# A change to a kernel

A Trainium2 kernel in raw Bass. Each change is traced through the code before it is run; then its result is given, and at the end why.

## The inputs

From the reference program:

~~~python
D_MODEL = 1024
BATCH = 1
SEQ = 256
DEPTH = 1
CHUNK = 64
Q_BLOCK = 128
EPS = 1e-6
D_ATTN = D_MODEL // 2
HEAD_DIM = 64
N_HEADS = D_ATTN // HEAD_DIM
N_IDX_HEADS = 4
IDX_DIM = 64
TOPK_MAX = 256
D_POOL = D_MODEL // 2
POOL_WINDOWS = (2, 4, 8, 16)
N_POOL_GROUPS = len(POOL_WINDOWS)
POOL_GROUP_DIM = D_POOL // N_POOL_GROUPS
N_BRANCH = 2
N_EXPERTS = 32
TOP_K_EXPERTS = 4
D_EXPERT = D_MODEL
SWIGLU_LIMIT = 7.0
SWIGLU_ALPHA = 1.702
_WIDTHS = (D_ATTN, D_ATTN, D_ATTN, N_IDX_HEADS * IDX_DIM, IDX_DIM, N_IDX_HEADS, D_POOL, N_BRANCH * D_MODEL)
D_IN_PROJ = sum(_WIDTHS)
SPLIT_OFFSETS = tuple(int(v) for v in np.cumsum(_WIDTHS)[:-1])
kernel_name = "hybrid_dsa_pool_moe_block"
_drawn_inputs = setup_inputs
def setup_inputs(seed: int = 0) -> dict:
    key = jax.random.key(seed)
    ks = jax.random.split(key, 20)
    f32 = jnp.float32
    nrm = lambda k, shape, s: jax.random.normal(k, shape, f32) * s
    return {
        "x": nrm(ks[0], (BATCH, SEQ, D_MODEL), 1.0),
        "attn_norm_g": 1.0 + nrm(ks[1], (DEPTH, D_MODEL), 0.05),
        "w_in": nrm(ks[2], (DEPTH, D_MODEL, D_IN_PROJ), D_MODEL ** -0.5),
        "q_norm_g": 1.0 + nrm(ks[3], (DEPTH, HEAD_DIM), 0.05),
        "k_norm_g": 1.0 + nrm(ks[4], (DEPTH, HEAD_DIM), 0.05),
        "pool_w": nrm(ks[5], (DEPTH, N_POOL_GROUPS, POOL_GROUP_DIM, POOL_GROUP_DIM), POOL_GROUP_DIM ** -0.5),
        "pool_b": nrm(ks[6], (DEPTH, D_POOL), 0.02),
        "pool_scale": 1.0 + nrm(ks[7], (DEPTH, D_POOL), 0.05),
        "w_branch_attn": nrm(ks[8], (DEPTH, D_ATTN, D_MODEL), D_ATTN ** -0.5),
        "w_branch_pool": nrm(ks[9], (DEPTH, D_POOL, D_MODEL), D_POOL ** -0.5),
        "w_out": nrm(ks[10], (DEPTH, D_MODEL, D_MODEL), D_MODEL ** -0.5),
        "ffn_norm_g": 1.0 + nrm(ks[11], (DEPTH, D_MODEL), 0.05),
        "router_w": nrm(ks[12], (DEPTH, D_MODEL, N_EXPERTS), D_MODEL ** -0.5),
        "router_b": nrm(ks[13], (DEPTH, N_EXPERTS), 0.01),
        "expert_w1": nrm(ks[14], (DEPTH, N_EXPERTS, D_MODEL, 2 * D_EXPERT), D_MODEL ** -0.5),
        "expert_b1": nrm(ks[15], (DEPTH, N_EXPERTS, 2 * D_EXPERT), 0.02),
        "expert_w2": nrm(ks[16], (DEPTH, N_EXPERTS, D_EXPERT, D_MODEL), D_EXPERT ** -0.5),
        "expert_b2": nrm(ks[17], (DEPTH, N_EXPERTS, D_MODEL), 0.02),
    }
def setup_inputs(seed=0):
    import zlib
    import numpy as np
    out = dict(_drawn_inputs(seed))
    spreads = {}
    factors = {'q_norm_g': 4.13, 'k_norm_g': 3.072, 'expert_b1': 5.503, 'expert_b2': 6.362}
    for name, (base, spread) in spreads.items():
        noise = np.random.default_rng([zlib.crc32(name.encode()), seed]).standard_normal(out[name].shape)
        drawn = base * np.exp(spread * noise) if base else spread * noise
        out[name] = __import__('jax').numpy.asarray(drawn.astype(out[name].dtype))
    for name, factor in factors.items():
        out[name] = (out[name] * factor).astype(out[name].dtype)
    return out
~~~

## The kernel

This version passes the check below. Parts that the changes do not touch are left out, as marked.

~~~python
from contextlib import ExitStack
import concourse.bass as bass
from concourse import mybir
F32 = mybir.dt.float32
I32 = mybir.dt.int32
ALU = mybir.AluOpType
ACT = mybir.ActivationFunctionType
AX_X = mybir.AxisListType.X
P = 128
BANK = 512
EPS = 1e-6
CHUNK = 64
TOPK_MAX = 256
POOL_WINDOWS = (2, 4, 8, 16)
SWIGLU_LIMIT = 7.0
SWIGLU_ALPHA = 1.702
TOP_EXPERTS = 4
NOT_SELECTED = -1.0e30
INADMISSIBLE = -1.0e38
TAKEN = -3.0e38
SLOTS = 64
FIRST_SLOTS = 64
def block_kernel(nc, x, attn_norm_g, w_in, q_norm_g, k_norm_g, pool_w, pool_b, pool_scale,
                 w_branch_attn, w_branch_pool, w_out, ffn_norm_g, router_w, router_b,
                 expert_w1, expert_b1, expert_w2, expert_b2, out):
    _, T, D = x.shape
    HD = q_norm_g.shape[1]
    DA = w_branch_attn.shape[1]
    H = DA // HD
    G = len(POOL_WINDOWS)
    E = router_w.shape[2]
    FE = expert_w2.shape[2]
    IH, ID = 4, 64
    TT = T // P
    KD = D // P
    KA = DA // P
    TOPK = min(TOPK_MAX, T // 4)
    KEYS = [P * (tt + 1) for tt in range(TT)]
    KEY_AT = [0, KEYS[0]]
    KEYS_ALL = sum(KEYS)
    COL_IQ = 3 * DA
    COL_IK = COL_IQ + IH * ID
    COL_IW = COL_IK + ID
    COL_U = COL_IW + IH
    COL_G = COL_U + DA
    W_IDX = COL_U - COL_IQ
# ... lines 47 to 49 left out
    B_WA, B_WP, B_WO = B_G0 + 4, B_G0 + 5, B_G0 + 6
    N_BLOCKS = B_WO + 2
    POSITIONS = 6
    RING = 10
    CHUNK_N = 4096
    W1_ROWS, W2_ROWS = CHUNK_N // (2 * FE), CHUNK_N // D
    W1_CHUNKS, W2_CHUNKS = KD // W1_ROWS, KD // W2_ROWS
    CHUNKS = E * (W1_CHUNKS + W2_CHUNKS)
    SLOT_ORDER = (1, 9, 2, 3, 4, 6, 7, 8, 5, 0)
    with ExitStack() as ctx:
        def sb(name, shape, dt=F32):
            return ctx.enter_context(nc.sbuf_tensor(name, shape, dt))
        def sem(name):
            return ctx.enter_context(nc.semaphore(name))
        ring = sb("ring", [P, RING, CHUNK_N])
        S0 = POSITIONS
        def scratch(slot, at, size):
            flat = ring[:, :, :].rearrange("p s n -> p (s n)")
            base = S0 * CHUNK_N + slot * 2048 + at
            return flat[:, base:base + size]
# ... lines 70 to 95 left out
        hTe, act_e, gate_e, sig_e, lin_e, actT_e = (work[:, i] for i in range(6))
        out_e, rows_e = work[:, 6], work[:, 7]
# ... lines 98 to 100 left out
        putT = sb("putT", [P, TT * P])
# ... lines 102 to 104 left out
        ident = sb("ident", [P, P])
        ones = sb("ones", [P, P])
        before = sb("before", [P, P])
        slot_id = sb("slot_id", [P, 2 * SLOTS])
# ... lines 109 to 137 left out
        bank = [ctx.enter_context(nc.psum_tensor(f"bank{i}", [P, BANK], F32)) for i in range(8)]
        acc = bank[0:4]
        ps_gate, ps_lin, ps_out, ps_gather = bank[4:8]
        x_in = [sem(f"x_in{i}") for i in range(TT)]
        small_in = sem("small_in")
        block_in = [sem(f"block_in{i}") for i in range(N_BLOCKS)]
        b2_in = sem("b2_in")
        chunk_in = [sem(f"chunk_in{i}") for i in range(RING)]
        TAIL = ((0, 2), (2, 3), (3, 4))
        tail_in = [sem(f"tail_in{i}") for i in range(len(TAIL))]
        chunk_used = sem("chunk_used")
        names = """gain_in consts inv_ok ident_ok vec_row_ok vec_ps vec_ok x_rms x_norm xT_ps hT_dve hT_act
            idx_ps iw_ps idx_sb iw_sb k_ps q_ps kq_sq kq_ss kq_rms kq_norm dots_ps relu_ok mask_ok v_ps v_sb kT_ps kT_sb qT_ps qT_sb logit_ps masked negmax prob_ok uT_ps uT_sb
            gate_ps gate_sb probT_ps probT_sb attn_ps attn_ok attnT_ps attnT_sb diff_ok
            pooled_ps pooled_sb branch_ps merge_ok mergedT_ps mergedT_sb out_ps x1_ok x1_rms
            x1T_ps x1T_act x1T_dve rw_ok logits2_ps rt_top rt_exp rt_ok weight_ok logits2_read weightT_ps weightT_sb first_pick place_ps
            place_ok most_ok result_dve result_act stored bias_ok""".split()
        s = {n: sem(n) for n in names}
        dve_step, act_step, pool_step = sem("dve_step"), sem("act_step"), sem("pool_step")
        pick_ok, gathered, hTe_ok, gemm1, gate_ok, sig_ok, half_ok, glu_ok = (
            sem(n) for n in "pick_ok gathered hTe_ok gemm1 gate_ok sig_ok half_ok glu_ok".split())
        put_ok, put_ps, put_sb, actT_ps, actT_sb, gemm2, out_ok, lin_ok, rows_ok, rowsT_ps, scattered = (
            sem(n) for n in "put_ok put_ps put_sb actT_ps actT_sb gemm2 out_ok lin_ok rows_ok rowsT_ps scattered".split())
        acc_done = sem("acc_done")
        f_w, f_pick, f_ps, f_hT, f_g1, f_gate, f_sig, f_lin, f_half, f_glu, f_actT, f_actTs, f_g2, f_out, f_ids, f_rows, f_rowsT = (
            sem("f_" + n) for n in "w pick ps hT g1 gate sig lin half glu actT actTs g2 out ids rows rowsT".split())
        block = ctx.enter_context(nc.Block())
        class Chain:
            def __init__(self, eng, step):
                self.eng, self.step, self.n = eng, step, 0
            def link(self, ins):
                self.n += 1
                ins.then_inc(self.step, 1)
                self.eng.wait_ge(self.step, self.n)
        def at_block(i):
            return ring[:, i % POSITIONS, :]
        def block_w(i, width, rows=KD):
            return at_block(i)[:, 0:rows * width].rearrange("p (k n) -> p k n", k=rows)
        def heads(ap):
            return ap.rearrange("p (h d) -> p h d", h=H)
        def logit_ps(tt, h):
            if tt == 0:
                return bank[4 + h % 2][:, (h // 2) * P:(h // 2 + 1) * P]
            return bank[(2 if h % 2 == 0 else 0) + h // 4][:, (h // 2 % 2) * T:(h // 2 % 2 + 1) * T]
        def prob(tt, h):
            return probs[:, h, KEY_AT[tt]:KEY_AT[tt] + KEYS[tt]]
        PROB_JOBS = [[(0, 4 * j + i, 0) for i in range(4)] for j in range(2)] + [
            [(1, 2 * j + i // 2, i % 2) for i in range(4)] for j in range(4)]
        PROB_AT = {u: BANK * j + P * i for j, job in enumerate(PROB_JOBS) for i, u in enumerate(job)}
        GATE_BANK = [2, 3, 4, 5]
        def w1_chunk(e, c):
            return c if e == 0 else W1_CHUNKS + (e - 1) * (W1_CHUNKS + W2_CHUNKS) + c
        def w2_chunk(e, c):
            return (e + 1) * (W1_CHUNKS + W2_CHUNKS) + (W1_CHUNKS - W2_CHUNKS if e < E - 1 else -W2_CHUNKS) + c
        W1_LAST = [w1_chunk(e, W1_CHUNKS - 1) for e in range(E)]
        W2_LAST = [w2_chunk(e, W2_CHUNKS - 1) for e in range(E)]
        def chunk_slot(n):
            return ring[:, SLOT_ORDER[n % RING], :]
        def chunk_landed(n):
            return chunk_in[n % RING], 16 * (n // RING + 1)
        def w1_dram(e, c):
            rows = W1_ROWS * P
            return expert_w1[0][bass.ds(e, 1), c * rows:(c + 1) * rows, :].rearrange("a (p k) n -> p (a k n)", p=P)
        def w2_dram(e, c):
            rows = W2_ROWS * P
            return expert_w2[0][bass.ds(e, 1), c * rows:(c + 1) * rows, :].rearrange("a (p k) n -> p (a k n)", p=P)
        def every(ap, step, j):
            at = j // step * step * P
            return ap[:, at:at + step * P].rearrange("p (n k) -> p k n", k=step)[:, j % step, :]
        PASSES = -(-(T - FIRST_SLOTS) // SLOTS)
        PASS_DMAS = W1_CHUNKS + W2_CHUNKS
        def gather(pe, tt):
            for half in range(2):
                mm = pe.matmul(ps_gather[SLOTS * half:SLOTS * (half + 1), :], pick[:, tt, :],
                               xn[:, tt, half * BANK:(half + 1) * BANK], start=(tt == 0), stop=(tt == TT - 1))
            return mm
        def gather_first(pe, tt):
            for k in range(KD):
                at = (k % 4) * P + (k // 4) * SLOTS
                mm = pe.matmul(ps_gather[:, at:at + SLOTS], every(xn[:, tt, :], W1_ROWS, k), pick[:, tt, :],
                               start=(tt == 0 and k == 0), stop=(tt == TT - 1), skip_group_check=True)
            return mm
        def transpose_rows(pe):
            for j in range(4):
                mm = pe.transpose(ps_gather[:, j * P:(j + 1) * P], every(rows_e, W1_ROWS, j), ident[:, :])
            return mm
        def transpose_put(pe, dst=ps_out):
            for tt in range(TT):
                mm = pe.transpose(dst[:, tt * P:(tt + 1) * P], put[:, tt, :], ident[:, :])
            return mm
        def up_bias(pe, first=True):
            for q in range(4):
                dst = (ps_gate, ps_lin)[q // 2][SLOTS * (q % 2):SLOTS * (q % 2 + 1), :]
                rows = slice(E * q, E * (q + 1))
                mm = pe.matmul(dst, bias_pick[rows, :], b1_rows[rows, :], start=first, stop=not first, skip_group_check=True)
            return mm
        def up(pe, w, c, bias_first=True):
            for a in range(W1_ROWS):
                k = c * W1_ROWS + a
                at = (k % 4) * P + (k // 4) * SLOTS
                for q in range(4):
                    dst = (ps_gate, ps_lin)[q // 2][SLOTS * (q % 2):SLOTS * (q % 2 + 1), :]
                    col = a * 2 * FE + q * BANK
                    mm = pe.matmul(dst, hTe[:, at:at + SLOTS], w[:, col:col + BANK],
                                   start=(k == 0 and not bias_first), stop=(k == KD - 1 and bias_first), skip_group_check=True)
            return mm
        def transpose_act(pe):
            for j in range(4):
                mm = pe.transpose(ps_gate[:, j * P:(j + 1) * P], every(act_e, W2_ROWS, j), ident[:, :])
            return mm
        def down(pe, w, c, rows=range(W2_ROWS)):
            for a in rows:
                k = c * W2_ROWS + a
                at = (k % 4) * P + (k // 4) * SLOTS
                for half in range(2):
                    col = a * D + half * BANK
                    mm = pe.matmul(ps_out[SLOTS * half:SLOTS * (half + 1), :], actT_e[:, at:at + SLOTS],
                                   w[:, col:col + BANK], start=(k == 0), stop=(k == KD - 1))
            return mm
        def scatter(pe, done=None):
            for tt in range(TT):
                for half in range(2):
                    rows = halves(half)
                    mm = pe.matmul(acc[2 * tt + half][:, :], putT[rows, tt * P:(tt + 1) * P], out_e[rows, :],
                                   start=False, stop=True, skip_group_check=True)
                    if done is not None:
                        mm.then_inc(done, 1)
            return mm
        def build_pick(ids, e):
            for tt in range(TT):
                last = nc.vector.tensor_scalar(pick[:, tt, :], ids[:, 0:SLOTS], place[:, tt, bass.ds(e, 1)], None, ALU.is_equal)
            return last
        def build_put(ids, e):
            for tt in range(TT):
                last = nc.vector.tensor_scalar(put[:, tt, :], ids[:, :], place[:, tt, bass.ds(e, 1)],
                                               weight[:, tt, bass.ds(e, 1)], ALU.is_equal, ALU.mult)
            return last
        def build_bias_pick(e):
            return nc.vector.tensor_copy(bias_pick[:, :], mod_e[:, bass.ds(e, 1)].to_broadcast([P, SLOTS]))
        def rowsT_out():
            gain = vecs[:, V_G2:V_G2 + KD].rearrange("p (h j a) -> p j h a", h=2, a=1).to_broadcast([P, 4, 2, SLOTS])
            return nc.vector.tensor_tensor(hTe.rearrange("p (j h n) -> p j h n", j=4, h=2),
                                           ps_gather[:, :].rearrange("p (j h n) -> p j h n", j=4, h=2), gain, ALU.mult)
        def halves(parity):
            return slice(SLOTS * parity, SLOTS * (parity + 1))
        @block.sync
        def _(sp):
            for tt in range(TT):
                sp.dma_start(xs[:, tt, :], x[0, tt * P:(tt + 1) * P, :]).then_inc(x_in[tt], 16)
            def used(i):
                done, n = {B_IDX: (s["idx_ps"], 2), B_K: (s["k_ps"], TT), B_Q: (s["q_ps"], TT), B_V: (s["v_ps"], TT),
                           B_U: (s["uT_ps"], 2), B_WA: (s["branch_ps"], 2 * TT), B_WP: (s["branch_ps"], 2 * TT),
                           B_WO: (s["out_ps"], 2 * TT + 1)}.get(i, (s["gate_ps"], TT * (i - B_G0 + 1)))
                sp.wait_ge(done, n)
# ... lines 292 to 307 left out
            def load_w1(e, c):
                n = w1_chunk(e, c)
                sp.dma_start(chunk_slot(n), w1_dram(e, c)).then_inc(chunk_in[n % RING], 16)
            def load_w2(e, c):
                n = w2_chunk(e, c)
                sp.dma_start(chunk_slot(n), w2_dram(e, c)).then_inc(chunk_in[n % RING], 16)
# ... lines 314 to 323 left out
            for c in (0, 1):
                load_w1(1, c)
            sp.wait_ge(s["mergedT_ps"], 2 * TT)
            for c in (2, 3):
                load_w1(1, c)
            used(B_WO)
            for c in range(W2_CHUNKS):
                load_w2(0, c)
            def slot_free(n):
                if n in W1_LAST:
                    sp.wait_ge(gemm1, W1_LAST.index(n) + 1)
                elif n in W2_LAST:
                    sp.wait_ge(gemm2, W2_LAST.index(n) + 1)
                else:
                    sp.wait_ge(chunk_used, n + 1 - sum(last < n for last in W1_LAST + W2_LAST))
            for e in range(1, E):
                if e < E - 1:
                    for c in range(W1_CHUNKS):
                        slot_free(w1_chunk(e + 1, c) - RING)
                        load_w1(e + 1, c)
                for c in range(W2_CHUNKS):
                    slot_free(w2_chunk(e, c) - RING)
                    if (e, c) != (E - 1, W2_CHUNKS - 1):
                        load_w2(e, c)
                        continue
                    n, src = w2_chunk(e, c), w2_dram(e, c)
                    for i, (a, b) in enumerate(TAIL):
                        sp.dma_start(chunk_slot(n)[:, a * D:b * D], src[:, a * D:b * D]).then_inc(tail_in[i], 16)
            sp.wait_ge(s["most_ok"], 1)
            most_reg = sp.value_load(most_i[0:1, 0:1], min_val=0, max_val=T)
            with sp.If(most_reg > FIRST_SLOTS):
                with sp.Fori(0, PASSES) as r:
                    with sp.Fori(0, E) as e:
                        sp.wait_ge(acc_done, (r * E + e) * (2 * TT) + 2 * TT)
                        for c in range(W1_CHUNKS):
                            sp.dma_start(ring[:, c, :], w1_dram(e, c)).then_inc(f_w, 16)
                        for c in range(W2_CHUNKS):
                            sp.dma_start(ring[:, W1_CHUNKS + c, :], w2_dram(e, c)).then_inc(f_w, 16)
            for j in range(2 * TT):
                tt, cols = j // 2, slice((j % 2) * BANK, (j % 2 + 1) * BANK)
                sp.wait_ge((s["result_dve"], s["result_act"])[j % 2], tt + 1)
                sp.dma_start(out[0, tt * P:(tt + 1) * P, cols], xs[:, tt, cols]).then_inc(s["stored"], 16)
            sp.wait_ge(s["stored"], 16 * 2 * TT)
        @block.gpsimd
# ... lines 368 to 396 left out
        def _(act):
# ... lines 398 to 434 left out
            def square_heads(n, src):
                if n:
                    act.wait_ge(s["kq_ss"], n)
                nc.scalar.activation(squares, src, ACT.Square).then_inc(s["kq_sq"], 1)
                act.wait_ge(s["kq_ss"], n + 1)
                nc.scalar.activation(head_ss[:, n, :], head_ss[:, n, :], ACT.Sqrt, bias=eps[:, 0:1],
                                     scale=1.0 / HD).then_inc(s["kq_rms"], 1)
# ... lines 442 to 467 left out
            def sigmoid(c, tt):
                n = TT * c + tt
                act.wait_ge(s["gate_ps"], n + 1)
                nc.scalar.activation(gates[:, tt, c * BANK:(c + 1) * BANK], bank[GATE_BANK[n % 4]][:, :],
                                     ACT.Sigmoid).then_inc(s["gate_sb"], 1)
            def probT_out(j):
                act.wait_ge(s["probT_ps"], j + 1)
                nc.scalar.copy(probsT[:, j * BANK:(j + 1) * BANK], bank[6 + j % 2][:, :]).then_inc(s["probT_sb"], 1)
# ... lines 476 to 501 left out
            def square_sum(tt, at, n, dst):
                chain.link(nc.scalar.activation(hTe[:, 0:n], xs[:, tt, at:at + n], ACT.Square, accum_out=dst))
# ... lines 504 to 519 left out
            act.wait_ge(s["x1T_ps"], 3)
            nc.scalar.copy(x1T[:, 2, :, :], bank[4][:, :].rearrange("p (k t) -> p k t", k=4)).then_inc(s["x1T_act"], 1)
            act.wait_ge(s["x1_ok"], 5)
            square_sum(1, 3 * BANK // 2, BANK // 2, rms1)
            nc.scalar.activation(rms1, rms1, ACT.Sqrt, bias=more1, scale=1.0 / D).then_inc(s["x1_rms"], 1)
            for tt in range(TT):
                act.wait_ge(s["rt_top"], tt + 1)
                nc.scalar.activation(rexp[:, tt, :], logit[:, tt, :], ACT.Exp, bias=rsum[:, tt, 0:1]).then_inc(s["rt_exp"], 1)
            chain.link(nc.scalar.activation(stats[:, 0, 0:1], eps[:, 0:1], ACT.Sigmoid))
            def sigmoid_gate(e):
                act.wait_ge(gate_ok, e + 1)
                nc.scalar.activation(sig_e, gate_e, ACT.Sigmoid, scale=SWIGLU_ALPHA).then_inc(sig_ok, 1)
            def rows_out(e):
                act.wait_ge(gathered, e)
                nc.scalar.copy(rows_e, ps_gather[:, :]).then_inc(rows_ok, 1)
            def actT_out(e):
                act.wait_ge(actT_ps, e + 1)
                nc.scalar.copy(actT_e, ps_gate[:, :]).then_inc(actT_sb, 1)
            def putT_out(e):
                act.wait_ge(put_ps, e + 1)
                if e == 0:
                    nc.scalar.copy(weightT, ps_out[:, T:2 * T]).then_inc(s["weightT_sb"], 1)
                if e == E - 1:
                    act.wait_ge(scattered, 1)
                nc.scalar.copy(putT[:, :], (ps_gather if e == E - 1 else ps_out)[:, 0:T]).then_inc(put_sb, 1)
            def out_out(e):
                act.wait_ge(gemm2, e + 1)
                nc.scalar.copy(out_e, ps_out[:, :]).then_inc(out_ok, 1)
            sigmoid_gate(0)
            putT_out(0)
            rows_out(1)
            actT_out(0)
            for e in range(E - 1):
                sigmoid_gate(e + 1)
                if e + 2 < E:
                    rows_out(e + 2)
                out_out(e)
                actT_out(e + 1)
                putT_out(e + 1)
            out_out(E - 1)
            act.wait_ge(s["most_ok"], 1)
            most_reg = act.value_load(most_i[0:1, 0:1], min_val=0, max_val=T)
            with act.If(most_reg > FIRST_SLOTS):
                with act.Fori(0, PASSES * E) as n:
                    act.wait_ge(f_ps, n + 1)
                    nc.scalar.copy(putT[:, :], ps_out[:, 0:T])
                    nc.scalar.copy(rows_e, ps_gather[:, :]).then_inc(f_rows, 1)
                    act.wait_ge(f_gate, n + 1)
                    nc.scalar.activation(sig_e, gate_e, ACT.Sigmoid, scale=SWIGLU_ALPHA).then_inc(f_sig, 1)
                    act.wait_ge(f_actT, n + 1)
                    nc.scalar.copy(actT_e, ps_gate[:, :]).then_inc(f_actTs, 1)
                    act.wait_ge(f_g2, n + 1)
                    nc.scalar.copy(out_e, ps_out[:, :]).then_inc(f_out, 1)
                act.wait_ge(acc_done, 2 * TT * (PASSES * E + 1))
            for tt in range(TT):
                act.wait_ge(acc_done, 2 * tt + 2)
                nc.scalar.copy(xs[:, tt, BANK:D], acc[2 * tt + 1][:, :]).then_inc(s["result_act"], 1)
        @block.vector
        def _(dve):
# ... lines 579 to 597 left out
            def norm_heads(n, src, dst):
                dve.wait_ge(s["kq_sq"], n + 1)
                nc.vector.tensor_reduce(head_ss[:, n, :], heads(squares), AX_X, ALU.add).then_inc(s["kq_ss"], 1)
                dve.wait_ge(s["kq_rms"], n + 1)
                chain.link(nc.vector.reciprocal(head_ss[:, n, :], head_ss[:, n, :]))
                inv = head_ss[:, n, :].rearrange("p (h a) -> p h a", a=1).to_broadcast([P, H, HD])
                nc.vector.tensor_tensor(heads(dst), heads(src), inv, ALU.mult).then_inc(s["kq_norm"], 1)
# ... lines 605 to 665 left out
            def add_out(n, tt, cols, ps):
                dve.wait_ge(s["out_ps"], n)
                nc.vector.tensor_tensor(xs[:, tt, cols], xs[:, tt, cols], ps, ALU.add).then_inc(s["x1_ok"], 1)
# ... lines 669 to 683 left out
            def weigh(tt):
                dve.wait_ge(s["rt_exp"], tt + 1)
                chain.link(nc.vector.tensor_tensor(rexp[:, tt, :], rexp[:, tt, :], chosen[:, tt, :], ALU.mult))
                chain.link(nc.vector.tensor_reduce(rsum[:, tt, 1:2], rexp[:, tt, :], AX_X, ALU.add))
                chain.link(nc.vector.reciprocal(rsum[:, tt, 2:3], rsum[:, tt, 1:2]))
                share = rexp[:, tt, :].rearrange("p (a e) -> p a e", a=1).to_broadcast([P, 4, E])
                nc.vector.tensor_scalar(weight[:, tt, :].rearrange("p (a e) -> p a e", a=4), share, rsum[:, tt, 2:3], None,
                                        ALU.mult).then_inc(s["weight_ok"], 1)
            def locate(tt):
                dve.wait_ge(s["place_ps"], tt + 1)
                nc.vector.scalar_tensor_tensor(out=place[:, tt, :], in0=ps_out[:, tt * E:(tt + 1) * E], scalar=1.0,
                                               in1=chosen[:, tt, :], op0=ALU.add, op1=ALU.mult).then_inc(s["place_ok"], 1)
                dve.wait_ge(s["place_ok"], tt + 1)
                nc.vector.tensor_scalar(pick[:, tt, :], slot_id[:, 0:SLOTS], place[:, tt, 0:1], None, ALU.is_equal).then_inc(s["first_pick"], 1)
# ... lines 698 to 712 left out
            weigh(0)
            def rows_in(e):
                dve.wait_ge(rowsT_ps, e + 1)
                rowsT_out().then_inc(hTe_ok, 1)
            def glu(e):
                dve.wait_ge(gemm1, e + 1)
                nc.vector.tensor_scalar(gate_e, ps_gate[:, :], SWIGLU_LIMIT, None, ALU.min).then_inc(gate_ok, 1)
                nc.vector.tensor_scalar(lin_e, ps_lin[:, :], SWIGLU_LIMIT, -SWIGLU_LIMIT, ALU.min, ALU.max).then_inc(lin_ok, 1)
                dve.wait_ge(gate_ok, e + 1)
                dve.wait_ge(lin_ok, e + 1)
                nc.vector.scalar_tensor_tensor(out=lin_e, in0=lin_e, scalar=1.0, in1=gate_e, op0=ALU.add,
                                               op1=ALU.mult).then_inc(half_ok, 1)
                dve.wait_ge(half_ok, e + 1)
                dve.wait_ge(sig_ok, e + 1)
                nc.vector.tensor_tensor(act_e, lin_e, sig_e, ALU.mult).then_inc(glu_ok, 1)
            rows_in(0)
            build_pick(slot_id, 1).then_inc(pick_ok, 1)
            weigh(1)
            dve.wait_ge(s["weight_ok"], TT)
            build_put(slot_id, 0).then_inc(put_ok, 1)
            for e in range(E):
                glu(e)
                if e < E - 1:
                    build_bias_pick(e + 1).then_inc(s["bias_ok"], 1)
                    rows_in(e + 1)
                    if e < E - 2:
                        build_pick(slot_id, e + 2).then_inc(pick_ok, 1)
                    dve.wait_ge(put_ps, e + 1)
                    build_put(slot_id, e + 1).then_inc(put_ok, 1)
            most_reg = dve.value_load(most_i[0:1, 0:1], min_val=0, max_val=T)
            with dve.If(most_reg > FIRST_SLOTS):
                with dve.Fori(0, PASSES) as r:
                    dve.wait_ge(acc_done, r * (2 * TT * E) + 2 * TT)
                    nc.vector.tensor_scalar(slot_id[:, :], slot_id[:, :], float(SLOTS), None, ALU.add).then_inc(f_ids, 1)
                    with dve.Fori(0, E) as e:
                        n = r * E + e
# ... lines 749 to 751 left out
                        build_pick(slot_id, e)
                        build_put(slot_id, e).then_inc(f_pick, 1)
                        dve.wait_ge(f_rowsT, n + 1)
                        rowsT_out().then_inc(f_hT, 1)
                        dve.wait_ge(f_g1, n + 1)
                        nc.vector.tensor_scalar(gate_e, ps_gate[:, :], SWIGLU_LIMIT, None, ALU.min).then_inc(f_gate, 1)
                        nc.vector.tensor_scalar(lin_e, ps_lin[:, :], SWIGLU_LIMIT, -SWIGLU_LIMIT, ALU.min, ALU.max).then_inc(f_lin, 1)
                        dve.wait_ge(f_gate, n + 1)
                        dve.wait_ge(f_lin, n + 1)
                        nc.vector.scalar_tensor_tensor(out=lin_e, in0=lin_e, scalar=1.0, in1=gate_e, op0=ALU.add,
                                                       op1=ALU.mult).then_inc(f_half, 1)
                        dve.wait_ge(f_half, n + 1)
                        dve.wait_ge(f_sig, n + 1)
# ... lines 765 to 770 left out
        def _(pe):
# ... lines 772 to 792 left out
            def project(i, tt, dst, done):
                w = block_w(i, BANK)
                for k in range(KD):
                    mm = pe.matmul(dst, hT[:, k, tt * P:(tt + 1) * P], w[:, k, :], start=(k == 0), stop=(k == KD - 1))
                mm.then_inc(done, 1)
# ... lines 798 to 818 left out
            def transpose_kq(n):
                src, dst, done = (kn, bank[n], s["kT_ps"]) if n < TT else (qn, bank[4 + n], s["qT_ps"])
                pe.wait_ge(s["kq_norm"], n + 1)
                for j in range(KA):
                    mm = pe.transpose(dst[:, j * P:(j + 1) * P], src[:, n % TT, j * P:(j + 1) * P], ident[:, :])
                mm.then_inc(done, 1)
# ... lines 825 to 854 left out
            def gate(c, tt):
                n = TT * c + tt
                if tt == 0:
                    pe.wait_ge(block_in[B_G0 + c], 16)
                if n >= 4:
                    pe.wait_ge(s["gate_sb"], n - 3)
                project(B_G0 + c, tt, bank[GATE_BANK[n % 4]][:, :], s["gate_ps"])
            def transpose_probs(j):
                for i, (tt, h, kb) in enumerate(PROB_JOBS[j]):
                    mm = pe.transpose(bank[6 + j % 2][:, i * P:(i + 1) * P], prob(tt, h)[:, kb * P:(kb + 1) * P], ident[:, :])
                mm.then_inc(s["probT_ps"], 1)
            def attend(tt):
                for h in range(H):
                    for kb in range(tt + 1):
                        at = PROB_AT[(tt, h, kb)]
                        mm = pe.matmul(bank[tt][:, h * HD:(h + 1) * HD], probsT[:, at:at + P], v[:, kb, h * HD:(h + 1) * HD],
                                       start=(kb == 0), stop=(kb == tt))
                mm.then_inc(s["attn_ps"], 1)
# ... lines 873 to 910 left out
            def branches(j):
                tt, half = j // 2, j % 2
                if j >= 2:
                    pe.wait_ge(s["merge_ok"], j - 1)
                else:
                    pe.wait_ge(s["gate_sb"], 2 * (j + 3))
                for n, (src, i) in enumerate(((attnT, B_WA), (pooledT, B_WP))):
                    w = block_w(i, D, KA)
                    for k in range(KA):
                        mm = pe.matmul(bank[2 + 2 * (j % 2) + n][:, :], src[:, k, tt * P:(tt + 1) * P],
                                       w[:, k, half * BANK:(half + 1) * BANK], start=(k == 0), stop=(k == KA - 1))
                mm.then_inc(s["branch_ps"], 1)
            def transpose_merged(tt):
                for half in range(2):
                    pe.wait_ge(s["merge_ok"], 2 * tt + half + 1)
                    if tt:
                        pe.wait_ge(s["mergedT_sb"], half + 1)
                    else:
                        pe.wait_ge(s["attnT_sb"], TT)
                    for j in range(4):
                        mm = pe.transpose(bank[6 + half][:, j * P:(j + 1) * P], merged[:, tt, (4 * half + j) * P:(4 * half + j + 1) * P], ident[:, :])
                    mm.then_inc(s["mergedT_ps"], 1)
            def project_out(tt, cols, ps, blocks=range(KD)):
                pe.wait_ge(s["mergedT_sb"], 2 * tt + 2)
                for k in blocks:
                    w = block_w(B_WO + k // 4, D, KD // 2)
                    mm = pe.matmul(ps, mergedT[tt][:, k, :], w[:, k % 4, cols], start=(k == 0), stop=(k == KD - 1))
                if k == KD - 1:
                    mm.then_inc(s["out_ps"], 1)
            def transpose_x1(tt, blocks, ps):
                for j, k in enumerate(blocks):
                    mm = pe.transpose(ps[:, j * P:(j + 1) * P], every(xs[:, tt, :], W1_ROWS, k), ident[:, :])
                mm.then_inc(s["x1T_ps"], 1)
            def route(tt, blocks):
                for k in blocks:
                    mm = pe.matmul(bank[(7, 4)[tt]][:, 0:E], x1T[:, 2 * tt + k // 4, k % 4, :], rw[:, k, :], start=(k == 0), stop=(k == KD - 1))
                if k == KD - 1:
                    mm.then_inc(s["logits2_ps"], 1)
            def place_tokens(tt):
                pe.wait_ge(s["rt_ok"], tt + 1)
                for at, w in (((0, before), (E, ones), (2 * E, ones)), ((E, before), (2 * E, ones)))[tt]:
                    mm = pe.matmul(ps_out[:, at:at + E], w[:, :], chosen[:, tt, :], start=(tt == 0 and at == 0),
                                   stop=True, skip_group_check=True)
                mm.then_inc(s["place_ps"], 1)
            def transpose_weight():
                pe.wait_ge(s["weight_ok"], TT)
                for tt in range(TT):
                    pe.transpose(ps_out[:, T + tt * P:T + (tt + 1) * P], weight[:, tt, :], ident[:, :])
            X1_FIRST = (1, 2)
            def add_x1(j):
                return pe.matmul(acc[j][:, :], ident[:, :], xs[:, j // 2, (j % 2) * BANK:(j % 2 + 1) * BANK],
                                 start=j in X1_FIRST, stop=True, skip_group_check=True)
            def start_acc():
                pe.wait_ge(s["weightT_sb"], 1)
                pe.wait_ge(b2_in, 16 * 4)
                for j in range(2 * TT):
                    rows = slice(E * j, E * (j + 1))
                    pe.matmul(acc[j][:, :], weightT[rows, (j // 2) * P:(j // 2 + 1) * P], b2_rows[rows, :],
                              start=j not in X1_FIRST, stop=True, skip_group_check=True)
# ... lines 970 to 1010 left out
            pe.wait_ge(s["logits2_read"], 2)
            pe.wait_ge(s["bias_ok"], 1)
            up_bias(pe)
            place_tokens(1)
            pe.wait_ge(s["first_pick"], 2)
            gather_first(pe, 1).then_inc(rowsT_ps, 1)
            add_x1(1)
            def up_expert(e):
                if e:
                    pe.wait_ge(s["bias_ok"], e + 1)
                    pe.wait_ge(actT_sb, e)
                    up_bias(pe)
                pe.wait_ge(hTe_ok, e + 1)
                for c in range(W1_CHUNKS):
                    n = w1_chunk(e, c)
                    pe.wait_ge(*chunk_landed(n))
                    mm = up(pe, chunk_slot(n), c)
                    if c < W1_CHUNKS - 1:
                        mm.then_inc(chunk_used, 1)
                mm.then_inc(gemm1, 1)
            def down_expert(e):
                pe.wait_ge(actT_sb, e + 1)
                pe.wait_ge(put_sb, e + 1)
                for c in range(W2_CHUNKS):
                    n = w2_chunk(e, c)
                    pe.wait_ge(*chunk_landed(n))
                    mm = down(pe, chunk_slot(n), c)
                    if c < W2_CHUNKS - 1:
                        mm.then_inc(chunk_used, 1)
                mm.then_inc(gemm2, 1)
            def down_last():
                pe.wait_ge(actT_sb, E)
                pe.wait_ge(out_ok, E - 1)
                n = w2_chunk(E - 1, 0)
                pe.wait_ge(*chunk_landed(n))
                down(pe, chunk_slot(n), 0)
                scatter(pe).then_inc(scattered, 1)
                n = w2_chunk(E - 1, 1)
                for i, (a, b) in enumerate(TAIL):
                    pe.wait_ge(tail_in[i], 16)
                    mm = down(pe, chunk_slot(n), 1, range(a, b))
                mm.then_inc(gemm2, 1)
            def gather_expert(e):
                pe.wait_ge(pick_ok, e)
                for tt in range(TT):
                    mm = gather(pe, tt)
                mm.then_inc(gathered, 1)
            def transpose_act_expert(e):
                pe.wait_ge(glu_ok, e + 1)
                transpose_act(pe).then_inc(actT_ps, 1)
            def transpose_rows_expert(e):
                pe.wait_ge(rows_ok, e)
                transpose_rows(pe).then_inc(rowsT_ps, 1)
            def transpose_put_expert(e):
                pe.wait_ge(put_ok, e + 1)
                if e and e < E - 1:
                    pe.wait_ge(out_ok, e)
                transpose_put(pe, ps_gather if e == E - 1 else ps_out).then_inc(put_ps, 1)
            up_expert(0)
            transpose_weight()
            transpose_put_expert(0)
            gather_expert(1)
            transpose_act_expert(0)
            transpose_rows_expert(1)
            for e in range(E - 1):
                up_expert(e + 1)
                if e == 0:
                    start_acc()
                if e + 2 < E:
                    gather_expert(e + 2)
                down_expert(e)
                transpose_act_expert(e + 1)
                if e + 2 < E:
                    transpose_rows_expert(e + 2)
                    pe.wait_ge(out_ok, e + 1)
                    scatter(pe)
                transpose_put_expert(e + 1)
                if e == E // 2:
                    for j in range(2 * TT):
                        if j not in X1_FIRST:
                            add_x1(j)
            down_last()
            pe.wait_ge(put_sb, E)
            pe.wait_ge(out_ok, E)
            scatter(pe, acc_done)
            pe.wait_ge(s["most_ok"], 1)
            most_reg = pe.value_load(most_i[0:1, 0:1], min_val=0, max_val=T)
            with pe.If(most_reg > FIRST_SLOTS):
                with pe.Fori(0, PASSES * E) as n:
                    pe.wait_ge(f_pick, n + 1)
# ... lines 1101 to 1120 left out
_INS = ["x", "attn_norm_g", "w_in", "q_norm_g", "k_norm_g", "pool_w", "pool_b", "pool_scale", "w_branch_attn",
        "w_branch_pool", "w_out", "ffn_norm_g", "router_w", "router_b", "expert_w1", "expert_b1", "expert_w2",
        "expert_b2"]
_OUTS = [((1, 256, 1024), "float32")]
def kernel(**inputs):
# ... lines 1126 to 1131 left out
    for name in _INS:
        a = _np.ascontiguousarray(inputs[name])
        arrays[f"in_{name}_dram"] = a
        args.append(nc.dram_tensor(f"in_{name}_dram", a.shape, _mybir.dt.from_np(a.dtype), kind="ExternalInput").ap())
    for i, (shape, dtype) in enumerate(_OUTS):
        dt = _mybir.dt.from_np(_np.dtype(dtype))
        args.append(nc.dram_tensor(f"out_{i}_dram", shape, dt, kind="ExternalOutput").ap())
# ... lines 1139 to 1142 left out
~~~

## The check

Each version is built for the chip and then run in the instruction-level simulator with its race detector on. The run must end, and the outputs must be finite and agree with the reference within bounds. A version can fail by a data race, a semaphore race, a deadlock, NaN or inf, wrong values, a read of memory that it has not written, or a refusal by the build. The simulator fills memory that was never written with NaN and refuses most reads of bytes that still belong to an earlier tile.

## Change 1, to the kernel above

~~~diff
--- before.py
+++ after.py
@@ -145,6 +145,7 @@
         chunk_in = [sem(f"chunk_in{i}") for i in range(RING)]
         TAIL = ((0, 2), (2, 3), (3, 4))
         tail_in = [sem(f"tail_in{i}") for i in range(len(TAIL))]
+        late_in = sem("late_in")
         chunk_used = sem("chunk_used")
         names = """gain_in consts inv_ok ident_ok vec_row_ok vec_ps vec_ok x_rms x_norm xT_ps hT_dve hT_act
             idx_ps iw_ps idx_sb iw_sb k_ps q_ps kq_sq kq_ss kq_rms kq_norm dots_ps relu_ok mask_ok v_ps v_sb kT_ps kT_sb qT_ps qT_sb logit_ps masked negmax prob_ok uT_ps uT_sb
@@ -156,8 +157,8 @@
         dve_step, act_step, pool_step = sem("dve_step"), sem("act_step"), sem("pool_step")
         pick_ok, gathered, hTe_ok, gemm1, gate_ok, sig_ok, half_ok, glu_ok = (
             sem(n) for n in "pick_ok gathered hTe_ok gemm1 gate_ok sig_ok half_ok glu_ok".split())
-        put_ok, put_ps, put_sb, actT_ps, actT_sb, gemm2, out_ok, lin_ok, rows_ok, rowsT_ps, scattered = (
-            sem(n) for n in "put_ok put_ps put_sb actT_ps actT_sb gemm2 out_ok lin_ok rows_ok rowsT_ps scattered".split())
+        put_ok, put_ps, put_sb, actT_ps, actT_sb, gemm2, out_ok, lin_ok, rows_ok, rowsT_ps = (
+            sem(n) for n in "put_ok put_ps put_sb actT_ps actT_sb gemm2 out_ok lin_ok rows_ok rowsT_ps".split())
         acc_done = sem("acc_done")
         f_w, f_pick, f_ps, f_hT, f_g1, f_gate, f_sig, f_lin, f_half, f_glu, f_actT, f_actTs, f_g2, f_out, f_ids, f_rows, f_rowsT = (
             sem("f_" + n) for n in "w pick ps hT g1 gate sig lin half glu actT actTs g2 out ids rows rowsT".split())
@@ -186,9 +187,12 @@
         PROB_AT = {u: BANK * j + P * i for j, job in enumerate(PROB_JOBS) for i, u in enumerate(job)}
         GATE_BANK = [2, 3, 4, 5]
         def w1_chunk(e, c):
+            if e == E - 1:
+                return CHUNKS - W1_CHUNKS - W2_CHUNKS + c
             return c if e == 0 else W1_CHUNKS + (e - 1) * (W1_CHUNKS + W2_CHUNKS) + c
         def w2_chunk(e, c):
-            return (e + 1) * (W1_CHUNKS + W2_CHUNKS) + (W1_CHUNKS - W2_CHUNKS if e < E - 1 else -W2_CHUNKS) + c
+            at = (e + 1) * (W1_CHUNKS + W2_CHUNKS) - W2_CHUNKS
+            return at + c if e >= E - 2 else at + W1_CHUNKS + c
         W1_LAST = [w1_chunk(e, W1_CHUNKS - 1) for e in range(E)]
         W2_LAST = [w2_chunk(e, W2_CHUNKS - 1) for e in range(E)]
         def chunk_slot(n):
@@ -204,6 +208,8 @@
         def every(ap, step, j):
             at = j // step * step * P
             return ap[:, at:at + step * P].rearrange("p (n k) -> p k n", k=step)[:, j % step, :]
+        def pairs(ap, h):
+            return ap[:, :].rearrange("p (n k) -> p n k", k=W2_ROWS)[:, :, 2 * h:2 * h + 2]
         PASSES = -(-(T - FIRST_SLOTS) // SLOTS)
         PASS_DMAS = W1_CHUNKS + W2_CHUNKS
         def gather(pe, tt):
@@ -231,8 +237,8 @@
                 rows = slice(E * q, E * (q + 1))
                 mm = pe.matmul(dst, bias_pick[rows, :], b1_rows[rows, :], start=first, stop=not first, skip_group_check=True)
             return mm
-        def up(pe, w, c, bias_first=True):
-            for a in range(W1_ROWS):
+        def up(pe, w, c, rows=range(W1_ROWS), bias_first=True):
+            for a in rows:
                 k = c * W1_ROWS + a
                 at = (k % 4) * P + (k // 4) * SLOTS
                 for q in range(4):
@@ -241,8 +247,8 @@
                     mm = pe.matmul(dst, hTe[:, at:at + SLOTS], w[:, col:col + BANK],
                                    start=(k == 0 and not bias_first), stop=(k == KD - 1 and bias_first), skip_group_check=True)
             return mm
-        def transpose_act(pe):
-            for j in range(4):
+        def transpose_act(pe, blocks=range(4)):
+            for j in blocks:
                 mm = pe.transpose(ps_gate[:, j * P:(j + 1) * P], every(act_e, W2_ROWS, j), ident[:, :])
             return mm
         def down(pe, w, c, rows=range(W2_ROWS)):
@@ -337,10 +343,18 @@
                 else:
                     sp.wait_ge(chunk_used, n + 1 - sum(last < n for last in W1_LAST + W2_LAST))
             for e in range(1, E):
-                if e < E - 1:
+                if e < E - 2:
                     for c in range(W1_CHUNKS):
                         slot_free(w1_chunk(e + 1, c) - RING)
                         load_w1(e + 1, c)
+                if e == E - 1:
+                    for c in range(W1_CHUNKS - 1):
+                        slot_free(w1_chunk(e, c) - RING)
+                        load_w1(e, c)
+                    n, src, half = w1_chunk(e, W1_CHUNKS - 1), w1_dram(e, W1_CHUNKS - 1), CHUNK_N // 2
+                    slot_free(n - RING)
+                    sp.dma_start(chunk_slot(n)[:, 0:half], src[:, 0:half]).then_inc(chunk_in[n % RING], 16)
+                    sp.dma_start(chunk_slot(n)[:, half:CHUNK_N], src[:, half:CHUNK_N]).then_inc(late_in, 16)
                 for c in range(W2_CHUNKS):
                     slot_free(w2_chunk(e, c) - RING)
                     if (e, c) != (E - 1, W2_CHUNKS - 1):
@@ -539,9 +553,7 @@
                 act.wait_ge(put_ps, e + 1)
                 if e == 0:
                     nc.scalar.copy(weightT, ps_out[:, T:2 * T]).then_inc(s["weightT_sb"], 1)
-                if e == E - 1:
-                    act.wait_ge(scattered, 1)
-                nc.scalar.copy(putT[:, :], (ps_gather if e == E - 1 else ps_out)[:, 0:T]).then_inc(put_sb, 1)
+                nc.scalar.copy(putT[:, :], ps_out[:, 0:T]).then_inc(put_sb, 1)
             def out_out(e):
                 act.wait_ge(gemm2, e + 1)
                 nc.scalar.copy(out_e, ps_out[:, :]).then_inc(out_ok, 1)
@@ -549,14 +561,22 @@
             putT_out(0)
             rows_out(1)
             actT_out(0)
-            for e in range(E - 1):
+            for e in range(E - 2):
                 sigmoid_gate(e + 1)
-                if e + 2 < E:
-                    rows_out(e + 2)
+                rows_out(e + 2)
                 out_out(e)
                 actT_out(e + 1)
                 putT_out(e + 1)
-            out_out(E - 1)
+            out_out(E - 2)
+            putT_out(E - 1)
+            for h in range(2):
+                act.wait_ge(gate_ok, E + h)
+                nc.scalar.activation(pairs(sig_e, h), pairs(gate_e, h), ACT.Sigmoid, scale=SWIGLU_ALPHA).then_inc(sig_ok, 1)
+            for h in range(2):
+                act.wait_ge(actT_ps, E + h)
+                nc.scalar.copy(actT_e[:, h * 2 * P:(h + 1) * 2 * P], ps_gate[:, h * 2 * P:(h + 1) * 2 * P]).then_inc(actT_sb, 1)
+            act.wait_ge(gemm2, E)
+            nc.scalar.copy(out_e[:, 0:BANK // 2], ps_out[:, 0:BANK // 2]).then_inc(out_ok, 1)
             act.wait_ge(s["most_ok"], 1)
             most_reg = act.value_load(most_i[0:1, 0:1], min_val=0, max_val=T)
             with act.If(most_reg > FIRST_SLOTS):
@@ -725,20 +745,36 @@
                 dve.wait_ge(half_ok, e + 1)
                 dve.wait_ge(sig_ok, e + 1)
                 nc.vector.tensor_tensor(act_e, lin_e, sig_e, ALU.mult).then_inc(glu_ok, 1)
+            def glu_last():
+                for h in range(2):
+                    dve.wait_ge(gemm1, E)
+                    nc.vector.tensor_scalar(pairs(gate_e, h), pairs(ps_gate, h), SWIGLU_LIMIT, None, ALU.min).then_inc(gate_ok, 1)
+                    nc.vector.tensor_scalar(pairs(lin_e, h), pairs(ps_lin, h), SWIGLU_LIMIT, -SWIGLU_LIMIT,
+                                            ALU.min, ALU.max).then_inc(lin_ok, 1)
+                for h in range(2):
+                    dve.wait_ge(gate_ok, E + h)
+                    dve.wait_ge(lin_ok, E + h)
+                    nc.vector.scalar_tensor_tensor(out=pairs(lin_e, h), in0=pairs(lin_e, h), scalar=1.0, in1=pairs(gate_e, h),
+                                                   op0=ALU.add, op1=ALU.mult).then_inc(half_ok, 1)
+                    dve.wait_ge(half_ok, E + h)
+                    dve.wait_ge(sig_ok, E + h)
+                    nc.vector.tensor_tensor(pairs(act_e, h), pairs(lin_e, h), pairs(sig_e, h), ALU.mult).then_inc(glu_ok, 1)
             rows_in(0)
             build_pick(slot_id, 1).then_inc(pick_ok, 1)
             weigh(1)
             dve.wait_ge(s["weight_ok"], TT)
             build_put(slot_id, 0).then_inc(put_ok, 1)
-            for e in range(E):
+            for e in range(E - 1):
                 glu(e)
-                if e < E - 1:
-                    build_bias_pick(e + 1).then_inc(s["bias_ok"], 1)
-                    rows_in(e + 1)
-                    if e < E - 2:
-                        build_pick(slot_id, e + 2).then_inc(pick_ok, 1)
-                    dve.wait_ge(put_ps, e + 1)
-                    build_put(slot_id, e + 1).then_inc(put_ok, 1)
+                build_bias_pick(e + 1).then_inc(s["bias_ok"], 1)
+                rows_in(e + 1)
+                if e < E - 2:
+                    build_pick(slot_id, e + 2).then_inc(pick_ok, 1)
+                dve.wait_ge(put_ps, e + 1)
+                build_put(slot_id, e + 1).then_inc(put_ok, 1)
+            glu_last()
+            dve.wait_ge(gemm2, E)
+            nc.vector.tensor_copy(out_e[:, BANK // 2:BANK], ps_out[:, BANK // 2:BANK]).then_inc(out_ok, 1)
             most_reg = dve.value_load(most_i[0:1, 0:1], min_val=0, max_val=T)
             with dve.If(most_reg > FIRST_SLOTS):
                 with dve.Fori(0, PASSES) as r:
@@ -1024,7 +1060,12 @@
                 for c in range(W1_CHUNKS):
                     n = w1_chunk(e, c)
                     pe.wait_ge(*chunk_landed(n))
-                    mm = up(pe, chunk_slot(n), c)
+                    if n == W1_LAST[E - 1]:
+                        up(pe, chunk_slot(n), c, range(0, 1))
+                        pe.wait_ge(late_in, 16)
+                        mm = up(pe, chunk_slot(n), c, range(1, W1_ROWS))
+                    else:
+                        mm = up(pe, chunk_slot(n), c)
                     if c < W1_CHUNKS - 1:
                         mm.then_inc(chunk_used, 1)
                 mm.then_inc(gemm1, 1)
@@ -1039,12 +1080,12 @@
                         mm.then_inc(chunk_used, 1)
                 mm.then_inc(gemm2, 1)
             def down_last():
-                pe.wait_ge(actT_sb, E)
-                pe.wait_ge(out_ok, E - 1)
+                pe.wait_ge(put_sb, E)
                 n = w2_chunk(E - 1, 0)
                 pe.wait_ge(*chunk_landed(n))
-                down(pe, chunk_slot(n), 0)
-                scatter(pe).then_inc(scattered, 1)
+                for h in range(2):
+                    pe.wait_ge(actT_sb, E + h)
+                    down(pe, chunk_slot(n), 0, range(2 * h, 2 * h + 2))
                 n = w2_chunk(E - 1, 1)
                 for i, (a, b) in enumerate(TAIL):
                     pe.wait_ge(tail_in[i], 16)
@@ -1063,35 +1104,40 @@
                 transpose_rows(pe).then_inc(rowsT_ps, 1)
             def transpose_put_expert(e):
                 pe.wait_ge(put_ok, e + 1)
-                if e and e < E - 1:
+                if e:
                     pe.wait_ge(out_ok, e)
-                transpose_put(pe, ps_gather if e == E - 1 else ps_out).then_inc(put_ps, 1)
+                transpose_put(pe).then_inc(put_ps, 1)
             up_expert(0)
             transpose_weight()
             transpose_put_expert(0)
             gather_expert(1)
             transpose_act_expert(0)
             transpose_rows_expert(1)
-            for e in range(E - 1):
+            for e in range(E - 2):
                 up_expert(e + 1)
                 if e == 0:
                     start_acc()
-                if e + 2 < E:
-                    gather_expert(e + 2)
+                gather_expert(e + 2)
                 down_expert(e)
                 transpose_act_expert(e + 1)
-                if e + 2 < E:
-                    transpose_rows_expert(e + 2)
-                    pe.wait_ge(out_ok, e + 1)
-                    scatter(pe)
+                transpose_rows_expert(e + 2)
+                pe.wait_ge(out_ok, e + 1)
+                scatter(pe)
                 transpose_put_expert(e + 1)
                 if e == E // 2:
                     for j in range(2 * TT):
                         if j not in X1_FIRST:
                             add_x1(j)
+            down_expert(E - 2)
+            pe.wait_ge(out_ok, E - 1)
+            scatter(pe)
+            transpose_put_expert(E - 1)
+            up_expert(E - 1)
+            for h in range(2):
+                pe.wait_ge(glu_ok, E + h)
+                transpose_act(pe, range(2 * h, 2 * h + 2)).then_inc(actT_ps, 1)
             down_last()
-            pe.wait_ge(put_sb, E)
-            pe.wait_ge(out_ok, E)
+            pe.wait_ge(out_ok, E + 1)
             scatter(pe, acc_done)
             pe.wait_ge(s["most_ok"], 1)
             most_reg = pe.value_load(most_i[0:1, 0:1], min_val=0, max_val=T)
~~~

### Trace

1. The hunks in order.
 - `late_in` is added and `scattered` removed. `w1_chunk`/`w2_chunk` are renumbered for the last experts.
 - `pairs` is a strided view of a [128, 512] operand. `up` gains `rows`, and `transpose_act` gains `blocks`.
 - The SP load order changes, and chunk 189 is split over `chunk_in[9]` and `late_in`.
 - ACT: `putT_out` always reads `ps_out` (bank 6). The last expert has half sigmoids, half copies of `ps_gate` (bank 4), and half a copy of `ps_out`.
 - DVE: `glu_last` and the other half copy of `ps_out`.
 - PE: expert 30 finishes before `up_expert(31)`. Transposes and `down_last` run by halves, and the final wait is `out_ok` 33.

2. Chunk numbers. The constants are E=32, W1_CHUNKS=4, W2_CHUNKS=2 and CHUNKS=192. First trips: w1(0)=0..3, w1(1)=4..7, w2(0)=8,9, w1(2)=10..13, w2(1)=14,15. End: w1(30)=178..181, w2(29)=182,183, w2(30)=184,185, w1(31)=186..189, w2(31)=190,191. PE consumes in the order up(30), down(29), down(30), up(31), down(31), which is the same. SP at e=29 loads w1(30) then w2(29), at e=30 w2(30), at e=31 w1(31) then w2(31). The orders agree.

3. Do the slot waits still name the right reader? Chunk 186 waits on 176 = w2(28,0) through `chunk_used`. Chunk 187 waits on 177, the last of w2(28), so `gemm2` 29. Chunk 191 waits on 181, so `gemm1` 31. Each is reached before PE needs the new chunk. `sum(last < n ...)` still counts the chunks that skip `chunk_used`.

4. Split chunk. Residue 9 is loaded 19 times, so `chunk_landed(189)` is 304, completed by the first half. Half is 2048 elements, exactly row a=0 of W1. `range(0, 1)` reads that part, and `pe.wait_ge(late_in, 16)` precedes `range(1, W1_ROWS)`. Covered.

5. Does the new `rows` parameter in front of `bias_first` break a caller? The printed callers pass neither positionally as a boolean. The overflow loop's call is left out, so nothing is claimed about it.

6. Expert 30 to 31 on PE. In the trip e=29, `gather_expert(31)` needs `pick_ok` 31: one before the DVE loop plus e=0..29 gives 31. `transpose_rows_expert(31)` makes `rowsT_ps` 32, and `rows_in(31)` makes `hTe_ok` 32. `bias_ok` reaches 32 from `build_bias_pick(31)`. `actT_sb` reaches 31 from ACT's `actT_out(30)`. `up_expert(31)` can therefore start.

7. Removal of `act.wait_ge(scattered, 1)`. The new order is `pe.wait_ge(out_ok, E - 1)`, `scatter(pe)`, then `transpose_put_expert(31)` into bank 6. `put_ps` 32 comes from a transpose after the scatter, and the Trainium skill's TensorE page states that matmuls complete in program order. `putT_out(31)` hence overwrites `putT` only after its old readers. `down_last` waits `put_sb` 32 before writing bank 6 and before the final scatter. The removal is closed.

8. Could the new queue orders deadlock? ACT after its loop runs `out_out(30)` (`gemm2` 31), then `putT_out(31)` (`put_ps` 32), then the sigmoids (`gate_ok` 32, 33). DVE finishes `build_put(31)` after `put_ps` 31, giving `put_ok` 32, and waits on `gemm1` 32. PE delivers in the order `gemm2` 31, `put_ps` 32, `gemm1` 32. No cycle.

9. Counts in `glu_last`. `gate_ok`, `lin_ok`, `half_ok`, `sig_ok` and `glu_ok` stand at 31 and get two increments each, matching the waits E+h = 32, 33. Each counter has a single incrementing engine with a FIFO queue. The multiply of half 0 reads `lin_e` after `half_ok` 32 and `sig_e` after `sig_ok` 32.

10. Shapes. `pairs` gives [128, 128, 2] at columns 4n+2h and 4n+2h+1. `every(act_e, 4, j)` takes columns 4n+j, so blocks 0,1 need half h=0 and blocks 2,3 need h=1. `down` for rows 0,1 reads `actT_e` only within columns 0..255, and chunk 1 comes after `actT_sb` 33. Values are right if accesses land. The DVE operations on PSUM take one PSUM input each, in fp32, which is legal.

11. Bank 4 during the halved transpose. PE transposes blocks 0,1 and increments `actT_ps` to 32. ACT then runs `nc.scalar.copy(actT_e[:, h * 2 * P:...], ps_gate[...])` on columns 0..255. PE waits only on `glu_ok` 33 before it writes blocks 2,3 to columns 256..511 of the same bank, all partitions. Does any line make PE wait for that ACT copy? `actT_sb` 32 is awaited only in `down_last`, later in PE order. DVE does not wait on it either. The columns are disjoint, but the bank and quadrants are the same, so a PE write and an ACT read are unordered. Whether they overlap depends on how long DVE's two half-1 operations take.

12. Bank 6 at the end. PE's last `down` gives `gemm2` 32. ACT: `act.wait_ge(gemm2, E)`, then a copy of `ps_out[:, 0:BANK // 2]`. DVE: `dve.wait_ge(gemm2, E)`, then a copy of `ps_out[:, BANK // 2:BANK]`. Both engines are idle by then: ACT's preceding copy gave `actT_sb` 33, which PE needed first, and DVE finished `glu_ok` 33. Both start on the same increment and each streams 256 columns from all 128 partitions of one bank. The Trainium skill's PSUM page counts ScalarE-read with VectorE-read on one bank and quadrant as a collision, also at disjoint columns. Nothing orders them.

13. Is `out_ok` a semaphore race, having now two incrementing engines? It stands at 31 and the only later wait is `out_ok` 33, which needs both increments. The halves of `out_e` are disjoint, and the previous scatter finished before `gemm2` 32. No fault here.

14. Weighing. Ring order, counts, lifetimes and values hold. Two PSUM bank conflicts remain: bank 4, PE write against ACT read, is met first. Bank 6, ACT read against DVE read, starts on a common semaphore and is practically certain to overlap. The remaining doubt is whether the detector charges accesses at disjoint columns, or two reads. The forecast is a data race by PSUM bank conflict.

Verdict before the run: it fails with a data race (chance of passing: 39 in 100).

### Result

The version failed with a data race.

~~~text
PsumBankConflict: PSUM bank conflict (core 0): PE WRITE(bank4) and the earlier Activation READ(bank4) both use PSUM bank 4, partitions 0-31, and nothing orders them: the earlier instruction is Activation instruction #271 and engine PE is only synchronized with Activation instructions through #270.
Prior Instruction I-1088 : ACT TensorCopy wait:S[actT_ps]>=32 out=[dt.float32@work_set+2560:[[4096, 128], [1, 256]]] in=[dt.float32@bank4_set:[[512, 128], [1, 256]]]  update:S[actT_sb]++1
Current Instruction I-5328 :  PE Matmult wait:S[glu_ok]>=33 out=[dt.float32@bank4_set+256:[[512, 128], [1, 128]]] in=[dt.float32@ident_set:[[128, 128], [1, 128]], dt.float32@work_set+514:[[4096, 128], [4, 128]]] start_tensor_calc=True stop_tensor_calc=True is_transpose=True tile_size=(128, 128) tile_position=(0, 0) 
~~~

## Trying a fix

Step 11 found it: ACT #271 is the first half copy out of `ps_gate` (bank 4), and the PE transpose after `glu_ok` 33 knows ACT only through #270. A repair needs separate banks. Step 12's bank 6 reads need separate quadrants; both cures keep the overlap.

~~~diff
--- before.py
+++ after.py
@@ -248,7 +248,7 @@
                                    start=(k == 0 and not bias_first), stop=(k == KD - 1 and bias_first), skip_group_check=True)
             return mm
-        def transpose_act(pe, blocks=range(4)):
+        def transpose_act(pe, blocks=range(4), dst=ps_gate):
             for j in blocks:
-                mm = pe.transpose(ps_gate[:, j * P:(j + 1) * P], every(act_e, W2_ROWS, j), ident[:, :])
+                mm = pe.transpose(dst[:, j * P:(j + 1) * P], every(act_e, W2_ROWS, j), ident[:, :])
             return mm
         def down(pe, w, c, rows=range(W2_ROWS)):
@@ -575,7 +575,8 @@
             for h in range(2):
                 act.wait_ge(actT_ps, E + h)
-                nc.scalar.copy(actT_e[:, h * 2 * P:(h + 1) * 2 * P], ps_gate[:, h * 2 * P:(h + 1) * 2 * P]).then_inc(actT_sb, 1)
+                nc.scalar.copy(actT_e[:, h * 2 * P:(h + 1) * 2 * P],
+                               (ps_gate, ps_lin)[h][:, h * 2 * P:(h + 1) * 2 * P]).then_inc(actT_sb, 1)
             act.wait_ge(gemm2, E)
-            nc.scalar.copy(out_e[:, 0:BANK // 2], ps_out[:, 0:BANK // 2]).then_inc(out_ok, 1)
+            nc.scalar.copy(out_e[halves(0), :], ps_out[halves(0), :]).then_inc(out_ok, 1)
             act.wait_ge(s["most_ok"], 1)
             most_reg = act.value_load(most_i[0:1, 0:1], min_val=0, max_val=T)
@@ -775,5 +776,5 @@
             glu_last()
             dve.wait_ge(gemm2, E)
-            nc.vector.tensor_copy(out_e[:, BANK // 2:BANK], ps_out[:, BANK // 2:BANK]).then_inc(out_ok, 1)
+            nc.vector.tensor_copy(out_e[halves(1), :], ps_out[halves(1), :]).then_inc(out_ok, 1)
             most_reg = dve.value_load(most_i[0:1, 0:1], min_val=0, max_val=T)
             with dve.If(most_reg > FIRST_SLOTS):
@@ -1136,5 +1137,5 @@
             for h in range(2):
                 pe.wait_ge(glu_ok, E + h)
-                transpose_act(pe, range(2 * h, 2 * h + 2)).then_inc(actT_ps, 1)
+                transpose_act(pe, range(2 * h, 2 * h + 2), (ps_gate, ps_lin)[h]).then_inc(actT_ps, 1)
             down_last()
             pe.wait_ge(out_ok, E + 1)
~~~

Blocks 2 and 3 go to bank 5, whose DVE reads precede `glu_ok` 32, while ACT reads bank 4. At the end ACT takes partitions 0-63 and DVE 64-127 of bank 6, so no quadrant is shared; `out_ok` 33 still counts both copies. The risks are a detector that judges whole banks and a later fault that the first stop hid. Counts and values stay as traced, so a pass is likely. Chance of passing: 88 in 100.

The patched version passed the check.

The diff puts the two halves of the transposes and their ACT copies in separate banks, and the run with it meets no conflict. The patch cures the fault and adds no wait. Each of the two last copies of `ps_out` now covers 512 columns of 64 partitions instead of 256 columns of 128. "A repair needs separate banks" claims too much: PE could instead wait for `actT_sb` at `E` before half 1, at the cost of the overlap. Likewise order would do at bank 6, where the partition split was not tested alone; the patched version was not run on a chip.

## Why change 1 failed

The rule that decides is on the Trainium skill's PSUM page and in the message: two engines need an order on one bank and quadrant, whatever columns they touch. In the passing kernel all four blocks were transposed before `actT_ps` rose, and the next bank 4 write came after a wait on `actT_sb`. ACT alone copied `ps_out` into `out_e`.

On that page an actual overlap on a chip raises PSUM_COLLISION, and the reader mostly gets wrong data.

The trace in hindsight. The forecast was right, and step 11 decided it: it holds in the bank, the two accesses and the missing wait.

The result settles one half of step 14's doubt: disjoint columns of one bank are charged for a PE write against an ACT read. Whether the checker charges step 12's two reads of bank 6 is not shown, since the first conflict stopped the simulation. The patched version does not have that pair: ACT copies `halves(0)` and DVE `halves(1)`, so the quadrants differ, and PE still waits for `out_ok` at `E + 1`. Step 5 left the overflow loop's `up` call open, because it is not printed.

To carry over. When a transpose and its PSUM evacuation are split into halves to overlap, check that each later PE write into that bank waits for the earlier half's copy, or goes to another bank or to quadrants that the copy does not read. Apply the same test when one bank's evacuation is shared between ScalarE and VectorE: disjoint columns do not separate them, disjoint quadrants do.
